# A change to a kernel

A Trainium2 kernel in Tile for eight cores. Each change is traced through the code before it is run; then its result is given, and at the end why.

## The inputs

From the reference program:

~~~python
D_MODEL = 1024
BATCH = 1
SEQ = 256
DEPTH = 2
GRID_W = 64
CTX_LEN = 256
N_EVEN = (DEPTH + 1) // 2
N_ODD = DEPTH // 2
EPS = 1e-6
CONV_CH = D_MODEL // 2
CONV_W = 3
NA_HEADS = 8
NA_HEAD_DIM = D_MODEL // 2 // NA_HEADS
NA_DIM = NA_HEADS * NA_HEAD_DIM
WIN_H = 8
WIN_W = 16
EVEN_IN = 3 * CONV_CH + 3 * NA_DIM
EVEN_OUT = CONV_CH + NA_DIM
RET_HEADS = 4
RET_QK_DIM = D_MODEL // RET_HEADS
RET_V_DIM = 2 * RET_QK_DIM
RET_CHUNK = 128
RET_QK = RET_HEADS * RET_QK_DIM
RET_V = RET_HEADS * RET_V_DIM
ODD_IN = 2 * RET_QK + 2 * RET_V
ROPE_BASE = 10000.0
N_GROUPS = 4
EXPERTS_PER_GROUP = 8
EXPERT_HIDDEN = D_MODEL // 4
TOP_K_IN_GROUP = 2
GROUP_HIDDEN = EXPERTS_PER_GROUP * EXPERT_HIDDEN
kernel_name = 'hybrid_dit_shortconv_natten_retnet_hmoe'
_drawn_inputs = setup_float32
def setup_float32(seed: int = 0) -> dict:
    key = jax.random.key(0)
    ks = jax.random.split(key, 24)
    f32 = jnp.float32
    D = D_MODEL
    def nrm(k, shape, s):
        return jax.random.normal(k, shape, f32) * s
    decay_base = -(5.0 + jnp.arange(RET_HEADS, dtype=f32)) * math.log(2.0)
    return {
        'x': nrm(ks[0], (BATCH, SEQ, D), 1.0),
        'c': nrm(ks[1], (BATCH, D), 1.0),
        'ctx': nrm(ks[2], (BATCH, CTX_LEN, D), 1.0),
        'c_ctx': nrm(ks[3], (D,), 1.0),
        'ada_w': nrm(ks[4], (DEPTH, D, 6 * D), 0.5 * D ** -0.5),
        'ada_b': nrm(ks[5], (DEPTH, 6 * D), 0.02),
        'norm1_g': 1.0 + nrm(ks[6], (DEPTH, D), 0.02),
        'norm2_g': 1.0 + nrm(ks[7], (DEPTH, D), 0.02),
        'w_in_e': nrm(ks[8], (N_EVEN, D, EVEN_IN), D ** -0.5),
        'conv_w': nrm(ks[9], (N_EVEN, CONV_W, CONV_CH), CONV_W ** -0.5),
        'na_rpb': nrm(ks[10], (N_EVEN, NA_HEADS, 2 * WIN_H - 1, 2 * WIN_W - 1), 0.1),
        'w_out_e': nrm(ks[11], (N_EVEN, EVEN_OUT, D), EVEN_OUT ** -0.5),
        'w_in_o': nrm(ks[12], (N_ODD, D, ODD_IN), D ** -0.5),
        'ret_decay_f': decay_base + nrm(ks[13], (N_ODD, RET_HEADS), 0.05),
        'ret_decay_b': decay_base + nrm(ks[14], (N_ODD, RET_HEADS), 0.05),
        'w_out_o': nrm(ks[15], (N_ODD, RET_V, D), RET_V ** -0.5),
        'router_gw': nrm(ks[16], (DEPTH, D, N_GROUPS), D ** -0.5),
        'router_gb': nrm(ks[17], (DEPTH, N_GROUPS), 0.01),
        'router_ew': nrm(ks[18], (DEPTH, D, N_GROUPS * EXPERTS_PER_GROUP), D ** -0.5),
        'router_eb': nrm(ks[19], (DEPTH, N_GROUPS * EXPERTS_PER_GROUP), 0.01),
        'moe_w1': nrm(ks[20], (DEPTH, N_GROUPS, D, GROUP_HIDDEN), D ** -0.5),
        'moe_w3': nrm(ks[21], (DEPTH, N_GROUPS, D, GROUP_HIDDEN), D ** -0.5),
        'moe_w2': nrm(ks[22], (DEPTH, N_GROUPS, GROUP_HIDDEN, D), EXPERT_HIDDEN ** -0.5),
        'final_g': 1.0 + nrm(ks[23], (D,), 0.02),
    }
def setup_float32(seed=0):
    import zlib
    import numpy as np
    out = dict(_drawn_inputs(seed))
    spreads = {}
    factors = {'norm1_g': 3.565,
     'norm2_g': 3.814,
     'na_rpb': 36.029,
     'router_gb': 27.945,
     'router_eb': 18.453,
     'final_g': 8.645}
    for name, (base, spread) in spreads.items():
        noise = np.random.default_rng([zlib.crc32(name.encode()), seed]).standard_normal(out[name].shape)
        drawn = base * np.exp(spread * noise) if base else spread * noise
        out[name] = jnp.asarray(drawn.astype(out[name].dtype))
    for name, factor in factors.items():
        out[name] = (out[name] * factor).astype(out[name].dtype)
    return out
def setup_inputs():
    return {k: jnp.asarray(v).astype(jnp.bfloat16) for k, v in setup_float32(0).items()}
~~~

## The kernel

This version passes the check below. Parts that the changes do not touch are left out, as marked.

~~~python
import contextlib
import numpy as np
import concourse.bass as bass
from concourse import mybir
F16 = mybir.dt.float16
BF = mybir.dt.bfloat16
F32 = mybir.dt.float32
I32 = mybir.dt.int32
ACT = mybir.ActivationFunctionType
OP = mybir.AluOpType
AX = mybir.AxisListType
GROUPS = [list(range(8))]
# ... lines 13 to 29 left out
def _consts():
# ... lines 31 to 72 left out
    off = {}
    cols = 0
    for n in order:
        off[n] = (cols, c[n].shape[1])
# ... lines 77 to 94 left out
    for row in range(34):
        bias = row >= 32
        hr = row - 32 if bias else row // 2 % 2
        sx = row % 2
        sel[row, 0] = (h == hr) & (((t >= 2) == (sx == 1)) | bias)
        for cc in range(2):
            sel[row, 1 + cc] = (q1 == 2 * hr + cc) & (sx == 0 or bias)
        sel[row, 3 + hr] = sx == 0 or bias
# ... lines 103 to 113 left out
    return arr, efb, off, f32, selr.reshape(34, 11 * 128).astype(np.float16)
def kernel(tc, ins, outs):
    nc = tc.nc
    arr, efb_np, off, f32arr, selr_np = _consts()
    d_c16 = nc.inline_tensor(arr, name="kc16")
# ... lines 119 to 121 left out
    SYNC = mybir.DependencyInfo(mybir.DependencyClass.Sync, mybir.DependencyReason.DATA)
    with (
        tc.sbuf_pool(name="wts", bufs=1) as wp,
# ... lines 125 to 127 left out
        tc.tile_pool(name="dr", bufs=1, space=bass.MemoryType.DRAM) as dp,
    ):
        def psum(shape, dt=F32):
            return pp.tile(shape, dt, name="ps", tag="ps")
        sp_pid = nc.sync.partition_id()
# ... lines 133 to 135 left out
        def load(out, in_, depth=3, after=None):
            d = nc.sync.dma_start(out=out, in_=in_)
            if depth and len(loads) >= depth:
                tc.add_manual_dep(d.ins, loads[-depth].ins.name, SYNC, reason="bounded prefetch")
            if after is not None:
                tc.add_manual_dep(d.ins, after.ins.name, SYNC, reason="behind the exchange")
            loads.append(d)
            return d
        c16 = wp.tile([128, arr.shape[1]], F16, name="c16")
        def K(n, lo=0, hi=None):
            o, w = off[n]
            return c16[:, o + lo : o + (w if hi is None else hi)]
# ... lines 148 to 151 left out
        region.enter_context(tc.manual_schedule(engines={ET.SP}))
        warmth = ap.tile([128, 1], F32, name="warmth")
        nc.vector.memset(warmth[:], 0.0)
        cvec = ap.tile([128, 2], BF, name="cvec")
        nc.sync.dma_start(out=cvec[:, 0:1], in_=ins["c"][0, :].rearrange("(p o) -> p o", o=1))
# ... lines 157 to 169 stand in the diff
        ada = wp.tile([128, 2, 6144], BF, name="ada", tag="A")
        adw = ins["ada_w"].rearrange("l p n -> p l n")
        load(ada[:, 0, 0:2048], adw[:, 0, 0:2048], depth=0)
        x_sb = ap.tile([128, 4, 1024], BF, name="x_sb", tag="X1")
        load(x_sb[:, 0:2], ins["x"][0].rearrange("(t p) d -> p t d", p=128), depth=0)
        nc.sync.dma_start(out=c16[:, 0:128], in_=d_c16[:, 0:128])
        bn = ap.tile([24, 128], BF, name="bn")
        nc.gpsimd.dma_start(out=bn[0:16], in_=ins["ada_b"][0, 0:2048].rearrange("(r p) -> r p", p=128))
        nc.gpsimd.dma_start(out=bn[16:24], in_=ins["norm1_g"][0].rearrange("(r p) -> r p", p=128))
        cw = ap.tile([128, 3], BF, name="cw")
        nc.vector.memset(cw[:], 0.0)
        nc.gpsimd.dma_start(out=cw[64:128], in_=ins["conv_w"][0].rearrange("j c -> c j"))
        wie = wp.tile([128, 8, 6, 64], BF, name="wie", tag="wie")
        wiev = ins["w_in_e"][0].rearrange("(k p) (s c) -> p k s c", p=128, s=6)
        def load_wie(dst, src, after=None):
            load(wie[:, :, dst, :], wiev[:, :, src, bass.ds(sp_pid * 64, 64)], depth=0, after=after)
# ... lines 186 to 189 left out
        def power(out, x, e, add=EPS):
            if add is not None:
                nc.vector.tensor_scalar(out=out, in0=x, scalar1=add, scalar2=None, op0=OP.add)
                x = out
            return nc.gpsimd.tensor_tensor(out, x, e[0 : out.shape[0], 0 : out.shape[1]], op=OP.pow)
        onesb = ap.tile([1, 128], BF, name="onesb")
        nc.vector.memset(onesb[:], 1.0)
        scv = ap.tile([128, 1], F32, name="scv")
        nc.vector.memset(scv[0:64], 0.125)
        nc.vector.memset(scv[64:128], 1.0)
        def warm0(n):
# ... lines 201 to 207 stand in the diff
        nc.vector.scalar_tensor_tensor(out=s2[:], in0=th_c[:], scalar=1.0, in1=cvec[:], op0=OP.add, op1=OP.mult)
        zs = ap.tile([128, 46], F16, name="zs")
        nc.vector.memset(zs[:], 0.0)
        nc.vector.tensor_scalar(out=zs[:, 22:24], in0=s2[:], scalar1=0.5, scalar2=None, op0=OP.mult)
# ... lines 212 to 224 stand in the diff
        nc.vector.tensor_copy(m0[:], p0[:].rearrange("p n s -> p (n s)"))
        m0a = ap.tile([128, 8, 32], F32, name="m0a")
# ... lines 227 to 249 stand in the diff
        rw = ap.tile([128, 2, 8, 36], BF, name="rw")
        rb = ap.tile([1, 2, 36], BF, name="rb")
        xo = ap.tile([128, 512], BF, name="xo")
        def small_loads(after):
            g = nc.gpsimd
            d = g.dma_start(out=selr[:].rearrange("p n f -> p (n f)"), in_=d_selr[:, :])
            tc.add_manual_dep(d.ins, after.ins.name, SYNC, reason="not urgent")
            with tc.issue_after(d.ins):
                for s, srct in enumerate((ins["x"], ins["ctx"])):
                    for h in range(2):
                        g.dma_start(
                            out=xo[64 * h + 32 * s : 64 * h + 32 * s + 32],
                            in_=srct[0].rearrange("(t p) d -> t p d", t=2)[:, bass.ds(pool_pid * 16, 16), 512 * h : 512 * h + 512],
                        )
                for n, src in enumerate((ins["norm2_g"][0], ins["norm1_g"][1], ins["norm2_g"][1], ins["final_g"][:])):
                    g.dma_start(out=ngr[2 * n : 2 * n + 2], in_=src.rearrange("(h f) -> h f", h=2))
        def small_loads2(after):
            g = nc.gpsimd
            d = g.dma_start(out=c32[:, 0:4].rearrange("p n f -> p (n f)"), in_=d_c32[:, 0:512])
            tc.add_manual_dep(d.ins, after.ins.name, SYNC, reason="not urgent")
            with tc.issue_after(d.ins):
                g.dma_start(
                    out=rw[:, :, :, 0:4].rearrange("p l k g -> p (l k) g"), in_=ins["router_gw"].rearrange("l (k p) g -> p (l k) g", p=128)
                )
# ... lines 274 to 279 stand in the diff
            g = nc.gpsimd
            d = g.dma_start(out=c16[:, NA:], in_=d_c16[:, NA:])
            tc.add_manual_dep(d.ins, after.ins.name, SYNC, reason="not urgent")
        def small_loads4(after):
            d = nc.gpsimd.dma_start(out=c32[:, 4:9].rearrange("p n f -> p (n f)"), in_=d_c32[:, 512:1152])
            tc.add_manual_dep(d.ins, after.ins.name, SYNC, reason="not urgent")
        w1, w3, w2 = {}, {}, {}
        def load_w13(l, hf, depth, after=None, which=(0, 1), half=(0, 1)):
            if l not in w1:
                w1[l] = wp.tile([128, 8, 1024], BF, name=f"w1_{l}", tag="w1")
                w3[l] = wp.tile([128, 8, 1024], BF, name=f"w3_{l}", tag="w3")
            cs = slice(512 * hf, 512 * hf + 512)
            for dst, src in [((w1[l], "moe_w1"), (w3[l], "moe_w3"))[i] for i in which]:
                v = ins[src][l, 0].rearrange("(k p) n -> p k n", p=128)
                for kh in half:
                    load(dst[:, 4 * kh : 4 * kh + 4, cs], v[:, 4 * kh : 4 * kh + 4, cs], depth, after)
        def load_w2(l, depth, after=None, which=range(4)):
            if l not in w2:
                w2[l] = wp.tile([128, 8, 1024], BF, name=f"w2_{l}", tag="w2")
            v = ins["moe_w2"][l, 0].rearrange("(k p) n -> p k n", p=128)
            for kh in which:
                load(w2[l][:, 2 * kh : 2 * kh + 2], v[:, 2 * kh : 2 * kh + 2], depth, after)
# ... lines 302 to 307 stand in the diff
                nc.scalar.activation(junk[:], x_sb[:, t], ACT.Square, scale=1.0 / 32, accum_out=ss0[:, t : t + 1])
            else:
                nc.vector.scalar_tensor_tensor(
                    out=junk[:], in0=x_sb[:, t], scalar=1.0 / 1024, in1=x_sb[:, t], op0=OP.mult, op1=OP.mult, accum_out=ss0[:, t : t + 1]
                )
        def rstd0(s):
            return power(rs0[:, 2 * s : 2 * s + 2], ss0[:, 2 * s : 2 * s + 2], mhalf)
        def diag(s):
            for t in (2 * s, 2 * s + 1):
# ... lines 317 to 323 stand in the diff
        bncol = ap.tile([128, 24], F32, name="bncol")
        nc.vector.tensor_copy(bncol[:], pbn[:])
        square(2)
        md = ap.tile([128, 2, 8, 2], F32, name="md")
        nc.vector.tensor_reduce(md[:].rearrange("p j k s -> p (j k s)"), m0a[:].rearrange("p r n -> p n r"), axis=AX.X, op=OP.add)
        nc.vector.tensor_tensor(
            md[:], md[:], bncol[:, 0:16].rearrange("p (j k) -> p j k", j=2).unsqueeze(3).to_broadcast([128, 2, 8, 2]), op=OP.add
        )
        nc.vector.scalar_tensor_tensor(
            out=md[:, 1], in0=md[:, 1], scalar=1.0,
            in1=bncol[:, 16:24].unsqueeze(2).to_broadcast([128, 8, 2]), op0=OP.add, op1=OP.mult,
# ... lines 335 to 352 left out
        def evac(s, k):
            o, i = hT[:, k, 256 * s : 256 * s + 256], pts[s][k // 2][:, k % 2]
            if k // 2 % 2 == 0:
                nc.vector.tensor_scalar(
                    out=o, in0=i, scalar1=md[:, 1, k, s : s + 1], scalar2=md[:, 0, k, s : s + 1], op0=OP.mult, op1=OP.add
# ... lines 358 to 362 left out
        rlast = rstd0(1)
# ... lines 364 to 368 left out
        warm0(2)
        project(0, 0)
        pts[1] = [psum([128, 2, 256]) for _ in range(4)]
        transpose_x(1)
        project(0, 1)
# ... lines 374 to 391 stand in the diff
        nc.vector.tensor_copy(kac, pg[1][:])
        project(1, 2)
        nc.scalar.copy(vax, pg[2][:])
        parts = {}
        def mod_matmuls(l, j0, j1, pm=None, part=None):
            n = 2 * (j1 - j0)
            if pm is None:
                pm = psum([2 * n, 512])
            for i in part or range(n):
                lo = 22 - 2 * i
                nc.tensor.matmul(
                    pm[:], lhsT=zs[:, lo : lo + 2 * n], rhs=ada[:, l, 1024 * j0 + 512 * i : 1024 * j0 + 512 * i + 512],
# ... lines 404 to 406 left out
        def mod_part(l, j0, j1, pm=None):
            n = 2 * (j1 - j0)
            if pm is None:
                pm = mod_matmuls(l, j0, j1)
            ms = ap.tile([2 * n, 512], F16, name=f"ms{l}{j0}", tag={(0, 2): "ms", (1, 0): "qkr", (1, 3): "at"}[l, j0])
            nc.scalar.copy(ms[:], pm[:])
            return ms
        def mod_tile(l, j0, j1, tag, after=None):
            n = 2 * (j1 - j0)
            p = ap.tile([34, j1 - j0, 512], F16, name=f"parts{l}{j0}", tag=tag)
            d = nc.gpsimd.dma_start(
                out=p[32:34], in_=ins["ada_b"][l, 1024 * j0 : 1024 * j1].rearrange("(j h f) -> h j f", h=2, f=512)
            )
            if after is not None:
                tc.add_manual_dep(d.ins, after.ins.name, SYNC, reason="behind the exchange")
# ... lines 422 to 442 left out
        for t in order:
# ... lines 444 to 447 left out
            if t < 2:
                nc.tensor.matmul(sc[t][:, 0:256], lhsT=K("flip"), rhs=biasm[:, t], start=False, stop=True)
        v_sb = ap.tile([128, 4, 64], F16, name="v_sb")
        pv = psum([128, 4, 64], F16)
        for t in range(4):
            nc.tensor.transpose(pv[:, t], vax[0:64, 128 * t : 128 * t + 128], K("ident")[0:64, 0:64])
        mod_matmuls(0, 2, 6, pm0, range(2, 8))
        for t in order:
            nk = 512 if t < 2 else 256
            nmx = tp.tile([128, 1], F32, name="nmx", bufs=4)
            nc.vector.tensor_reduce(nmx[:], sc[t][:, 0:nk], axis=AX.X, op=OP.max, negate=True)
            pe[t] = pes[t // 2][:, t % 2]
            ssum[t] = tp.tile([128, 1], F32, name="ssum", bufs=4)
# ... lines 461 to 467 stand in the diff
        def reduce_scatter(pieces):
            with tc.collective(replica_groups=GROUPS, shared_outs=[d for d, _ in pieces], sems=len(pieces)) as cc:
                incs = []
                for n, (dst, src) in enumerate(pieces):
                    incs.append(
                        cc.remote_dma_broadcast_einops(dst, src, remote_sem=cc.sems[n], rearrange="R (S a) n -> S (R a) n")
                    )
                trig = cc.last_trigger
                for n, (dst, _) in enumerate(pieces):
                    cc.wait_inc(cc.sems[n], incs[n], acquire=[dst])
            return trig
# ... lines 479 to 486 left out
        def normalize(t):
            nk = 512 if t < 2 else 256
            nc.vector.reciprocal(ssum[t][:], ssum[t][:])
            nc.vector.tensor_scalar(out=pe[t][:, 0:nk], in0=pe[t][:, 0:nk], scalar1=ssum[t][:], scalar2=None, op0=OP.mult)
        def transpose_p(t):
            k0 = 0 if t < 2 else 256
            pt = psum([128, 4, 128], F16)
            for kt in range(k0 // 128, 4):
                nc.tensor.transpose(pt[:, kt], pe[t][:, 128 * kt - k0 : 128 * kt - k0 + 128], K("ident"))
# ... lines 496 to 502 left out
        def mix_out(s):
            for t in (2 * s, 2 * s + 1):
                for hf in range(2):
                    pw = psum([128, 512])
                    nc.tensor.matmul(pw[:], lhsT=yT[:, 128 * t : 128 * t + 128], rhs=woe[:, 512 * hf : 512 * hf + 512], start=True, stop=True)
                    (nc.scalar.copy if hf else nc.vector.tensor_copy)(rsA[:, t, 512 * hf : 512 * hf + 512], pw[:])
        def gate_conv(s):
            nc.vector.tensor_tensor(yT[64:128, 256 * s : 256 * s + 256], pzc[64:128, s], qab[64:128, 256 * s : 256 * s + 256], op=OP.mult)
# ... lines 511 to 532 left out
        for i in range(3):
            load(ada[:, 1, 2048 * i : 2048 * i + 2048], adw[:, 1, 2048 * i : 2048 * i + 2048])
# ... lines 535 to 581 left out
        def warm(n):
            pm = psum([128, 512]) if n else None
            for _ in range(n):
                tc.keep_in_program_order(nc.tensor.matmul(pm[:], lhsT=K("ident"), rhs=c16[:, 0:512], start=True, stop=True))
        def own_sum(py, recv, tiles, NQ, sel=None, first=True, part=None, tmajor=False):
# ... lines 587 to 597 left out
        def residual(recv, tiles, g, xprev, nm):
            x = ap.tile([128, 512], F32, name=nm)
            sq = tp.tile([128, 2], F32, name="sq")
            pys = [psum([128, 256]) for _ in range(2)]
            for c in range(2):
                own_sum(pys[c], recv, tiles[0:2], 2, part=slice(256 * c, 256 * c + 256))
            for c in range(2):
                cs = slice(256 * c, 256 * c + 256)
                py = pys[c]
                own_sum(py, recv, tiles[2:4], 2, part=cs, first=False)
                t1 = tp.tile([128, 256], F32, name="t1", tag="f1")
                tc.keep_in_program_order(nc.vector.tensor_tensor(t1[:], py[:], g[:, cs], op=OP.mult))
                tc.keep_in_program_order(nc.vector.tensor_tensor(x[:, cs], t1[:], xprev[:, cs], op=OP.add))
                junk = tp.tile([128, 256], F16, name="junk3", tag="junk")
                nc.scalar.activation(junk[:], x[:, cs], ACT.Square, accum_out=sq[:, c : c + 1])
            return x, sq
        def shift_logits(l, shift, T, hTo=None):
            sb = ap.tile([16 * T, 36], F32, name=f"sb{l}", tag="sb")
            nc.scalar.copy(sb[:], router_logits(l, shift, T, True, hTo)[:])
# ... lines 617 to 622 left out
        def router_logits(l, h, T, bias, hTo=None):
            NT, NC_ = 16 * T, T
            if hTo is None:
                hTo = rows_T(h)
                warm(l)
# ... lines 628 to 632 left out
            if bias:
                nc.tensor.matmul(lg[:], lhsT=onesb[0:1, 0:NT], rhs=rb[:, l], start=False, stop=True)
# ... lines 635 to 637 left out
        def norm_mod(x, pair, gain, shift, out, sq=None, waiting=None, early=None, late=None, hot=0):
            W = x.shape[1]
            if sq is None:
                junk = tp.tile([128, W], F16, name="junk3", tag="junk")
                sq = tp.tile([128, 1], F32, name="sq1")
                nc.scalar.activation(junk[:], x[:], ACT.Square, accum_out=sq[:])
            n = sq.shape[1]
            if waiting is not None:
                waiting()
            pq = psum([128, 1])
            for i in range(n):
                nc.tensor.matmul(pq[:], lhsT=c32[:, pair], rhs=sq[:, i : i + 1], start=(i == 0), stop=(i == n - 1))
            rstd = tp.tile([128, 1], F32, name="rstd")
            if shift is not None or out is None:
                xg = tp.tile([128, W], F16, name="xg", tag="f2")
                nc.vector.tensor_tensor(xg[:], x[:], gain[:], op=OP.mult)
            pows.append(power(rstd[:], pq[:], mhalf))
            warm(hot)
            if early is not None:
                early(xg)
            if out is None:
                return xg, rstd
            if shift is None:
                nc.vector.scalar_tensor_tensor(out=out[:], in0=x[:], scalar=rstd[:], in1=gain[:], op0=OP.mult, op1=OP.mult)
            else:
                fixed(nc.vector.scalar_tensor_tensor(out=out[:], in0=xg[:], scalar=rstd[:], in1=shift[:], op0=OP.mult, op1=OP.add))
                if late is not None:
                    late(rstd)
        def gather_rows(dst, src):
            with tc.collective(replica_groups=GROUPS, shared_outs=[dst], sems=1) as cc:
                inc = cc.remote_dma_broadcast_einops(
                    dst, src, remote_sem=cc.sems[0], repeat="R (m a) f -> S (R a) (m f)", sizes={"a": 16}
                )
                trig = cc.last_trigger
                cc.wait_inc(cc.sems[0], inc, acquire=[dst])
            return trig
        def transposed(h):
            NC_ = h.shape[1] // 128
            pt = psum([128, NC_, 128], F16)
# ... lines 677 to 683 stand in the diff
            h = ap.tile([128, W], F16, name=f"h{l}", tag="hrow")
            lgp = []
            def scaled(rstd):
                lgs = tp.tile([NT, 36], F32, name="lgs", bufs=1)
                nc.vector.scalar_tensor_tensor(out=lgs[:], in0=lgp[0][:], scalar=rstd[0:NT], in1=rows[f"sb{l}"][:], op0=OP.mult, op1=OP.add)
                lgp.append(lgs)
            def route(gts):
# ... lines 691 to 697 left out
                nc.vector.tensor_scalar(out=pen[:], in0=gl, scalar1=ngm[:], scalar2=1e30, op0=OP.add, op1=OP.mult)
                nc.vector.tensor_tensor(
                    msk[:].rearrange("p (g e) -> p g e", g=4), el.rearrange("p (g e) -> p g e", g=4),
                    pen[:].unsqueeze(2).to_broadcast([NT, 4, 8]), op=OP.add,
                )
                nc.scalar.activation(ge[:], gl, ACT.Exp, bias=ngm[:], accum_out=gs[:])
                routing()
                nc.vector.max(top[:], msk[:])
                nc.vector.tensor_scalar(out=nm1[:], in0=top[:, 0:1], scalar1=-1.0, scalar2=None, op0=OP.mult)
                nc.scalar.activation(ex[:], msk[:], ACT.Exp, bias=nm1[:])
                nc.vector.tensor_scalar(out=rg[:], in0=gs[:], scalar1=2.0, scalar2=None, op0=OP.mult)
                nc.vector.reciprocal(rg[:], rg[:])
                nc.vector.scalar_tensor_tensor(
                    out=exs[:], in0=msk[:], scalar=top[:, 1:2], in1=ex[:], op0=OP.is_ge, op1=OP.mult, accum_out=den[:]
                )
                nc.vector.reciprocal(den[:], den[:])
                nc.vector.tensor_scalar(out=gts[:], in0=exs[:], scalar1=den[:], scalar2=rg[:], op0=OP.mult, op1=OP.mult)
            norm_mod(
                x, 0 if l == 0 else 1, gain, shift, h, sq, rows2_late if l else rows0_late,
                lambda xg: lgp.append(router_logits(l, xg, T, False)), scaled, hot=2 * l,
            )
            if mid is not None:
                mid()
            PW = W // NP
            hall = ap.tile([128, NP, NQ, T, PW], F16, name=f"hall{l}", tag="X1")
            gall = ap.tile([128, T, 32], F16, name=f"gall{l}")
            gts = tp.tile([NT, 32], F16, name="gts")
            with tc.collective(replica_groups=GROUPS, shared_outs=[hall[:, p] for p in range(NP)] + [gall[:]], sems=NP + 1) as cc:
# ... lines 726 to 732 left out
                trig = send(0)
                if after_hall is not None and NP == 1:
                    after_hall(trig)
                route(gts)
                inc1 = cc.remote_dma_broadcast_einops(
                    gall[:], gts[:], remote_sem=cc.sems[NP], repeat="R (t a) f -> S (R a) t f", sizes={"a": 16}
                )
                trig = cc.last_trigger
                if after_hall is not None and NP > 1:
                    after_hall(trig)
                for p in range(1, NP):
                    send(p)
                cc.wait_inc(cc.sems[NP], inc1, acquire=[gall[:]])
                for p in range(NP):
                    cc.wait_inc(cc.sems[p], incs[p], acquire=[hall[:, p]])
            if after_gates is not None:
                after_gates(trig)
            gm = ap.tile([128, T, 4], F16, name=f"gm{l}")
            gmx = tp.tile([128, T], F32, name="gmx")
            nc.vector.tensor_reduce(gmx[:], gall[:, :, bass.ds(dve_pid * 4, 4)], axis=AX.X, op=OP.max)
            sel = tp.tile([128, T], F16, name="sel")
            nsel = tp.tile([128, T], F32, name="nsel")
            nc.vector.tensor_scalar(out=sel[:], in0=gmx[:], scalar1=0.0, scalar2=None, op0=OP.is_gt)
            nc.vector.tensor_scalar(out=nsel[:], in0=gmx[:], scalar1=0.0, scalar2=4096.0, op0=OP.is_le, op1=OP.mult)
            pos = psum([128, T])
            nc.tensor.matmul(pos[:], lhsT=K("tri"), rhs=sel[:], start=True, stop=False)
            for t in range(T - 1):
                nc.tensor.matmul(
                    pos[:, t + 1 :], lhsT=ones16[:], rhs=sel[:, t : t + 1].to_broadcast([128, T - 1 - t]), start=False, stop=(t == T - 2)
# ... lines 762 to 768 left out
            def gathered(C, oh):
                hg = ap.tile([128, 8, C], F16, name="hg", tag="hg")
                c4 = 4 // NQ if NP > 1 else 0
                for k4 in range(2):
# ... lines 773 to 783 left out
                    if NP > 1:
                        dst, src = hg[:].rearrange("d (q p c) n -> d p q c n", q=NQ, p=NP)[:, k4], ph[:].rearrange("d (q c) n -> d q c n", q=NQ)
                    else:
                        dst, src = hg[:, 4 * k4 : 4 * k4 + 4], ph[:]
                    (nc.scalar.copy if k4 else nc.vector.tensor_copy)(dst, src)
                return hg
            def scattered(C, oh, tag):
                po = psum([128, T, 128], F16)
                for t in range(T):
                    nc.tensor.transpose(po[0:C, t], oh[:, t], K("ident"))
                ohT = ap.tile([128, T, 128], F16, name="ohT", tag=tag)
                nc.vector.tensor_copy(ohT[0:C], po[0:C])
                return ohT
            def second_more(C, hid, ohT):
                y = ap.tile([128, 1024], F16, name="y", tag="y")
                for hf in range(2):
                    py = psum([128, 512])
                    for m in range(8):
                        nc.tensor.matmul(
                            py[0:C], lhsT=hid[:, m], rhs=w2[l][:, m, 512 * hf : 512 * hf + 512], start=(m == 0), stop=(m == 7)
                        )
                    yo = y[0:C, 512 * hf : 512 * hf + 512]
                    if l:
                        nc.vector.tensor_tensor(yo, py[0:C], rows["g2f"][0:C, hf], op=OP.mult)
                    else:
                        (nc.scalar.copy if hf else nc.vector.tensor_copy)(yo, py[0:C])
                for t in range(T):
                    for hf in range(2):
                        psc = psum([128, 512])
                        nc.tensor.matmul(psc[:], lhsT=ohT[0:C, t], rhs=y[0:C, 512 * hf : 512 * hf + 512], start=True, stop=True)
                        dst = part[:, t, 512 * hf : 512 * hf + 512]
                        nc.vector.tensor_tensor(dst, psc[:], dst, op=OP.add)
            def second_main(hid, ohT):
                y = ap.tile([128, 1024], F16, name="y", tag="y")
                py = [psum([128, 256]) for _ in range(4)]
                def products(q, ms):
                    for m in ms:
                        nc.tensor.matmul(
                            py[q][0:C], lhsT=hid[:, m], rhs=w2[l][:, m, 256 * q : 256 * q + 256], start=(m == 0), stop=(m == 7)
                        )
                def take(q):
                    yo = y[0:C, 256 * q : 256 * q + 256]
                    if l:
                        nc.vector.tensor_tensor(yo, py[q][0:C], rows["g2f"][0:C, q // 2, 256 * (q % 2) : 256 * (q % 2) + 256], op=OP.mult)
                    else:
                        (nc.scalar.copy if q % 2 else nc.vector.tensor_copy)(yo, py[q][0:C])
                def scatter(q):
                    for t in range(0, T, 2):
                        psc = psum([128, 2, 256])
                        for tt in range(2):
                            nc.tensor.matmul(
                                psc[:, tt], lhsT=ohT[0:C, t + tt], rhs=y[0:C, 256 * q : 256 * q + 256], start=True, stop=True
                            )
                        act = (t == 2) if T == 4 else q < 3
# ... lines 838 to 846 left out
            def main_block():
                oh = tp.tile([128, T, C], F16, name="oh", tag="oh")
                for t in range(T):
                    nc.vector.tensor_scalar(
                        out=oh[:, t], in0=K("iota", 0, C), scalar1=posm[:, t : t + 1], scalar2=None, op0=OP.is_equal
                    )
                cnt = tp.tile([128, 1], F32, name="cnt")
                nc.vector.tensor_reduce(cnt[:], pcnt[:], axis=AX.X, op=OP.add)
                cnti = ap.tile([128, 1], I32, name=f"cnti{l}")
                nc.vector.tensor_copy(cnti[:], cnt[:])
                hg = gathered(C, oh)
                pgs = psum([4, C])
                for t in range(T):
                    nc.tensor.matmul(pgs[:], lhsT=gm[:, t], rhs=oh[:, t], start=(t == 0), stop=(t == T - 1))
                gs4 = tp.tile([4, C], F16, name="gs4", bufs=1)
                nc.vector.tensor_copy(gs4[:], pgs[:])
                ohT = scattered(C, oh, "ohT")
                pgt = psum([128, 4, C])
                for e in range(4):
# ... lines 866 to 871 stand in the diff
                    for w, p in ((w1[l], p1), (w3[l], p3)):
                        for mi in range(4):
                            m = 4 * g + mi
                            for k in range(8):
                                nc.tensor.matmul(
                                    p[:, mi], lhsT=w[:, k, 128 * m : 128 * m + 128], rhs=hg[:, k], start=(k == 0), stop=(k == 7)
                                )
                    th = tp.tile([128, 4, C], F32, name="th", tag="f1")
                    nc.scalar.activation(th[:], p1[:], ACT.Tanh, scale=0.5)
                    uu = tp.tile([128, 4, C], F32, name="uu", tag="f2")
                    nc.vector.scalar_tensor_tensor(out=uu[:], in0=th[:], scalar=1.0, in1=p1[:], op0=OP.add, op1=OP.mult)
                    vv = tp.tile([128, 2, 2, C], F32, name="vv", tag="f3")
                    nc.vector.tensor_tensor(
                        vv[:], p3[:].rearrange("p (e m) c -> p e m c", e=2),
                        gb[:, 2 * g : 2 * g + 2].unsqueeze(2).to_broadcast([128, 2, 2, C]), op=OP.mult,
                    )
                    nc.vector.tensor_tensor(hid[:, 4 * g : 4 * g + 4], uu[:], vv[:].rearrange("p e m c -> p (e m) c"), op=OP.mult)
                if before_second is not None:
                    before_second()
                second_main(hid, ohT)
                return cnti
            def more_block(base):
                oh = tp.tile([128, T, 128], F16, name="oh", tag="oh")
                for t in range(T):
                    nc.vector.tensor_scalar(
                        out=oh[:, t], in0=K("iota"), scalar1=base[:], scalar2=posm[:, t : t + 1], op0=OP.add, op1=OP.is_equal
                    )
                nc.vector.tensor_scalar(out=base[:], in0=base[:], scalar1=128.0, scalar2=None, op0=OP.add)
                hg = gathered(128, oh)
                pgt = psum([128, 4])
                for t in range(T):
                    nc.tensor.matmul(pgt[:], lhsT=oh[:, t], rhs=gm[:, t], start=(t == 0), stop=(t == T - 1))
# ... lines 904 to 906 left out
                for hf in range(2):
# ... lines 908 to 913 left out
                    nc.scalar.activation(th[:], p1[:], ACT.Tanh, scale=0.5)
                    uu = tp.tile([128, 512], F32, name="uu", tag="f2")
                    nc.vector.scalar_tensor_tensor(out=uu[:], in0=th[:], scalar=1.0, in1=p1[:], op0=OP.add, op1=OP.mult)
                    for e in range(2):
                        es = slice(256 * e, 256 * e + 256)
                        nc.vector.scalar_tensor_tensor(
                            out=hr[:, 512 * hf + 256 * e : 512 * hf + 256 * e + 256], in0=p3[:, es],
                            scalar=gt[:, 2 * hf + e : 2 * hf + e + 1], in1=uu[:, es], op0=OP.mult, op1=OP.mult,
# ... lines 922 to 924 left out
                for m in range(8):
                    nc.tensor.transpose(ph[:, m], hr[:, 128 * m : 128 * m + 128], K("ident"))
# ... lines 927 to 930 left out
            nc.gpsimd.memset(base[:], float(C))
            creg = nc.values_load(cnti[0:1, 0:1], min_val=0, max_val=128 * T)
            with tc.If(creg > C):
                with tc.For_i(C, creg, 128):
                    more_block(base)
            recv = ap.tile([128, T, 1024], F16, name=f"recv{l}", tag="V")
            trig = reduce_scatter([(flat(recv[:]), flat(part[:]))])
            return recv, trig
        sh2r = plain_row(0, 3, "sh2r")
        gn2 = gain_row(0, 4, 0, "gn2")
        g1r = plain_row(0, 2, "g1r")
        warm(4)
        shT = rows_T(sh2r, True)
        region.close()
        x1, sq1 = residual(rdA, ((2, False), (3, False), (0, False), (1, True)), g1r, xo, "x1")
        rows = {}
        ms1 = {}
        def rows0_late():
            rows["g2r"] = plain_row(0, 5, "g2r")
            rows["sb0"] = shift_logits(0, sh2r, 4, shT)
            warm(3)
        def rows2_late():
            rows["fin"] = norm_row(3, ap)
            warm(1)
        def while_routing1():
            rows["g2f"] = rows_full(5, "g2f", "g2f")
            warm(11)
        def while_routing0():
            ms1[0] = mod_matmuls(1, 0, 3)
            ms1[3] = mod_matmuls(1, 3, 6)
# ... lines 961 to 966 stand in the diff
            for sx in range(2):
                dtmp = tp.tile([128, 2, 256], F32, name="dtmp", tag="f3")
                dm = dmat[:, 2 * sx : 2 * sx + 2]
                nc.scalar.activation(dtmp[:], efv[:, 0, sx], ACT.Exp, scale=lgd[:, 0:1])
                nc.scalar.activation(dm, efv[:, 1, sx], ACT.Exp, scale=lgd[:, 1:2])
                nc.gpsimd.tensor_tensor(dm, dm, dtmp[:], op=OP.add if sx else OP.mult)
            for jt in range(2):
                d = dmat[:, jt, 128 * jt : 128 * jt + 128]
                nc.gpsimd.tensor_tensor(d, d, K("ident"), op=OP.add)
# ... lines 976 to 981 left out
        def after_gates0(trig):
            mod_gather1(trig)
            load_w2(0, 3, trig)
            big = wp.tile([128, 12288], BF, name="big", tag="A")
            L1["wio"] = wio = big[:, 0:8192].rearrange("p (k s c) -> p k s c", k=8, s=4)
            L1["woo"] = woo = big[:, 8192:10240].rearrange("p (k n) -> p k n", k=2)
            L1["efb"] = efb = big[:, 10240:12288].bitcast(F16)
            wiov = ins["w_in_o"][0].rearrange("(k p) n -> p k n", p=128)
            load(efb, d_efb[:, :], 3)
# ... lines 991 to 997 stand in the diff
        small_loads3(trig)
        sh1b = plain_row(1, 0, "sh1r")
        gn1b = gain_row(1, 1, 1, "gn1")
        sh2b = plain_row(1, 3, "sh2q", "q")
        gn2b = gain_row(1, 4, 2, "gn2q", "q")
        warm(4)
        shT = rows_T(sh2b, True)
        warm(2)
        rows["sb1"] = shift_logits(1, sh2b, 2, shT)
        wio, woo, dmat = L1["wio"], L1["woo"], L1["dmat"]
        warm(2)
        x2, sq2 = residual(recv, ((0, False), (1, False), (2, False), (3, True)), rows["g2r"], x1, "x2")
        xg1, rstd1 = norm_mod(x2, 0, gn1b, None, None, sq2, lambda: warm(3), hot=6)
        dg1 = ap.tile([128, 128], F16, name="dg1")
        nc.vector.tensor_scalar(out=dg1[:], in0=K("ident"), scalar1=rstd1[:], scalar2=None, op0=OP.mult)
        pt = psum([128, 4, 128])
        for c in range(4):
            cs = slice(128 * c, 128 * c + 128)
            nc.tensor.matmul(pt[:, c], lhsT=sh1b[:, cs], rhs=K("ident"), start=True, stop=False)
# ... lines 1017 to 1023 left out
        with tc.collective(replica_groups=GROUPS, shared_outs=[hTx, hTc], sems=2) as cc:
            for n, (dst, src) in enumerate(((hTx, h1o[0]), (hTc, h1o[1]))):
                inc = cc.remote_dma_broadcast_einops(
                    dst, src[:].rearrange("p t a k -> p (t a k)"), remote_sem=cc.sems[n], repeat="R p f -> S p R f"
                )
            trig = cc.last_trigger
# ... lines 1030 to 1032 left out
        warm(7)
        wog = woo.bitcast(F16)
        for k in range(2):
            for hf in range(2):
                cs = slice(512 * hf, 512 * hf + 512)
                nc.vector.tensor_tensor(wog[:, k, cs], woo[:, k, cs], g1f[:, hf], op=OP.mult)
# ... lines 1039 to 1041 left out
        small_loads4(trig)
# ... lines 1043 to 1049 left out
        qkr = ap.tile([128, 2, 2, 256], F16, name="qkr", tag="qkr")
# ... lines 1051 to 1059 left out
        def rope(dt):
            psw = psum([128, 2, 256])
            nc.tensor.matmul(psw[:].rearrange("p s n -> p (s n)"), lhsT=K("swap"), rhs=qk[:, dt], start=True, stop=True)
            ra = tp.tile([128, 2, 256], F32, name="ra", tag="f1")
            rb_ = tp.tile([128, 2, 256], F32, name="rb_", tag="f2")
            cosv = K("cos", 256 * dt, 256 * dt + 256).unsqueeze(1).to_broadcast([128, 2, 256])
            sinv = K("sin", 256 * dt, 256 * dt + 256).unsqueeze(1).to_broadcast([128, 2, 256])
            nc.vector.tensor_tensor(ra[:], qk[:, dt].rearrange("p (s n) -> p s n", s=2), cosv, op=OP.mult)
            nc.vector.tensor_tensor(rb_[:], psw[:], sinv, op=OP.mult)
            nc.vector.tensor_tensor(qkr[:, dt], ra[:], rb_[:], op=OP.add)
# ... lines 1070 to 1174 left out
        recv, _ = moe(1, 2, px, None, gn2b, sh2b, 96, 1, None, lambda: nc.scalar.copy(x3[:], px3[:]), while_routing1)
# ... lines 1176 to 1179 left out
        own_sum(px, recv, ((0, False), (1, True)), 4, first=False, tmajor=True)
# ... lines 1181 to 1198 left out
~~~

## The check

Each version is built for the chip and then run in the instruction-level simulator with its race detector on. The run must end, and the outputs must be finite and agree with the reference within bounds. A version can fail by a data race, a semaphore race, a deadlock, NaN or inf, wrong values, a read of memory that it has not written, or a refusal by the build. The simulator fills memory that was never written with NaN and refuses most reads of bytes that still belong to an earlier tile. Tile gives a tile its slot at its first write; tiles of one tag take their slots in the order in which the code first writes them, while other ready work may be reordered; a deadlock over slots is found when the kernel is built.

## Change 1, to the kernel above

~~~diff
--- before.py
+++ after.py
@@ -157,13 +157,11 @@
         nc.sync.dma_start(out=cvec[:, 1:2], in_=ins["c_ctx"][:].rearrange("(p o) -> p o", o=1))
         rpb_s = ap.tile([15, 128], BF, name="rpb_s")
         nc.vector.memset(rpb_s[:], 0.0)
-        nc.scalar.dma_start(out=rpb_s[:, 48:79], in_=ins["na_rpb"][0, 0])
+        nc.gpsimd.dma_start(out=rpb_s[:, 48:79], in_=ins["na_rpb"][0, 0])
         dec = ap.tile([1, 2], BF, name="dec")
-        nc.scalar.dma_start(out=dec[:, 0:1], in_=ins["ret_decay_f"][0:1, 0:1])
-        nc.scalar.dma_start(out=dec[:, 1:2], in_=ins["ret_decay_b"][0:1, 0:1])
         rpb_d = dp.tile([15, 128], BF, name="rpb_d")
         u = ap.tile([128, 2, 258], F16, name="u", tag="u2")
-        nc.gpsimd.memset(u[:], 0.0)
+        nc.vector.memset(u[:], 0.0)
         ones16 = ap.tile([128, 128], F16, name="ones16")
         nc.vector.memset(ones16[:], 1.0)
         nc.scalar.activation(warmth[:], warmth[:], ACT.Tanh)
@@ -201,7 +199,7 @@
             pm = psum([128, 512])
             for _ in range(n):
                 nc.tensor.matmul(pm[:], lhsT=ones16[:], rhs=u[:].rearrange("p s n -> p (s n)")[:, 0:512], start=True, stop=True)
-        warm0(8)
+        warm0(7)
         th_c = ap.tile([128, 2], F32, name="th_c")
         nc.scalar.activation(th_c[:], cvec[:], ACT.Tanh, scale=0.5)
         s2 = ap.tile([128, 2], F32, name="s2")
@@ -212,13 +210,6 @@
         p0 = psum([128, 16, 2])
         for n in range(16):
             p0_last = nc.tensor.matmul(p0[:, n], lhsT=ada[:, 0, 128 * n : 128 * n + 128], rhs=zs[:, 22:24], start=True, stop=True)
-        pdec = psum([128, 2])
-        nc.tensor.matmul(pdec[:], lhsT=onesb[:], rhs=dec[:], start=True, stop=True)
-        lgd = ap.tile([128, 2], F32, name="lgd")
-        nc.scalar.activation(lgd[:], pdec[:], ACT.Exp)
-        nc.vector.tensor_scalar(out=lgd[:], in0=lgd[:], scalar1=-1.0, scalar2=1.0, op0=OP.mult, op1=OP.add)
-        nc.scalar.activation(lgd[:], lgd[:], ACT.Ln)
-        nc.scalar.activation(warmth[:], warmth[:], ACT.Exp)
         warm0(5)
         load(x_sb[:, 2:4], ins["ctx"][0].rearrange("(t p) d -> p t d", p=128), depth=0, after=p0_last)
         m0 = ap.tile([128, 32], F32, name="m0")
@@ -227,23 +218,9 @@
         with tc.collective(replica_groups=GROUPS, shared_outs=[m0a[:]], sems=1) as cc:
             inc = cc.remote_dma_broadcast_einops(m0a[:], m0[:], remote_sem=cc.sems[0], repeat="R p f -> S p R f")
             cc.wait_inc(cc.sems[0], inc, acquire=[m0a[:]])
-        nc.gpsimd.dma_start(out=rpb_d[:, :], in_=rpb_s[:])
         for dst, src in ((0, 3), (1, 0), (2, 4), (3, 1), (4, 5), (5, 2)):
             load_wie(dst, src)
         NA = off["swap"][0]
-        nc.sync.dma_start(out=c16[:, 128:NA], in_=d_c16[:, 128:NA])
-        bias0 = ap.tile([128, 2, 4, 64], BF, name="bias0", tag="qkr")
-        for qt in range(2):
-            for q2 in range(2):
-                row = 7 - 2 * qt - q2
-                src = rpb_d[row : row + 4, :]
-                v = bass.AP(tensor=src.tensor, offset=src.offset, ap=[[1, 64], [128, 4], [1, 64]])
-                nc.sync.dma_start(out=bias0[64 * q2 : 64 * q2 + 64, qt], in_=v)
-        for i in range(2):
-            load(ada[:, 0, 2048 + 2048 * i : 4096 + 2048 * i], adw[:, 0, 2048 + 2048 * i : 4096 + 2048 * i])
-        woe = wp.tile([128, 1024], BF, name="woe")
-        load(woe[0:64], ins["w_out_e"][0, bass.ds(sp_pid * 64 + 512, 64), :])
-        load(woe[64:128], ins["w_out_e"][0, bass.ds(sp_pid * 64, 64), :])
         selr = ap.tile([34, 11, 128], F16, name="selr")
         c32 = wp.tile([128, 9, 128], F32, name="c32")
         ngr = ap.tile([8, 512], BF, name="ngr")
@@ -274,6 +251,8 @@
                 g.dma_start(
                     out=rw[:, :, :, 4:36].rearrange("p l k g -> p (l k) g"), in_=ins["router_ew"].rearrange("l (k p) g -> p (l k) g", p=128)
                 )
+                g.dma_start(out=dec[:, 0:1], in_=ins["ret_decay_f"][0:1, 0:1])
+                g.dma_start(out=dec[:, 1:2], in_=ins["ret_decay_b"][0:1, 0:1])
                 g.dma_start(out=rb[:, :, 0:4], in_=ins["router_gb"][:, :].unsqueeze(0))
                 g.dma_start(out=rb[:, :, 4:36], in_=ins["router_eb"][:, :].unsqueeze(0))
         def small_loads3(after):
@@ -302,6 +281,9 @@
         ss0 = ap.tile([128, 4], F32, name="ss0")
         rs0 = ap.tile([128, 4], F32, name="rs0")
         dg = ap.tile([128, 4, 128], F16, name="dg")
+        def after_pool(first, op):
+            tc.add_manual_dep(op.ins, first.ins.name, SYNC, reason="not urgent")
+            return op
         def square(t):
             junk = tp.tile([128, 1024], F16, name="junk")
             if t % 2 == 0:
@@ -317,7 +299,22 @@
                 nc.vector.tensor_scalar(out=dg[:, t], in0=K("ident"), scalar1=rs0[:, t : t + 1], scalar2=None, op0=OP.mult)
         square(0)
         square(1)
-        rstd0(0)
+        rfirst = rstd0(0)
+        after_pool(rfirst, nc.gpsimd.dma_start(out=rpb_d[:, :], in_=rpb_s[:]))
+        NA = off["swap"][0]
+        nc.sync.dma_start(out=c16[:, 128:NA], in_=d_c16[:, 128:NA])
+        bias0 = ap.tile([128, 2, 4, 64], BF, name="bias0", tag="qkr")
+        for qt in range(2):
+            for q2 in range(2):
+                row = 7 - 2 * qt - q2
+                src = rpb_d[row : row + 4, :]
+                v = bass.AP(tensor=src.tensor, offset=src.offset, ap=[[1, 64], [128, 4], [1, 64]])
+                nc.sync.dma_start(out=bias0[64 * q2 : 64 * q2 + 64, qt], in_=v)
+        for i in range(2):
+            load(ada[:, 0, 2048 + 2048 * i : 4096 + 2048 * i], adw[:, 0, 2048 + 2048 * i : 4096 + 2048 * i])
+        woe = wp.tile([128, 1024], BF, name="woe")
+        load(woe[0:64], ins["w_out_e"][0, bass.ds(sp_pid * 64 + 512, 64), :])
+        load(woe[64:128], ins["w_out_e"][0, bass.ds(sp_pid * 64, 64), :])
         pbn = psum([128, 24])
         nc.tensor.matmul(pbn[:], lhsT=bn[:], rhs=K("ident")[0:24, 0:24], start=True, stop=True)
         warm0(7)
@@ -374,18 +371,19 @@
         for k in (0, 2, 1, 3, 4, 6, 5, 7):
             evac(1, k)
         project(0, 2)
-        small_loads(rlast)
-        small_loads2(rlast)
         dcw = ap.tile([128, 3, 128], F16, name="dcw")
-        nc.gpsimd.tensor_tensor(
+        dcwi = nc.gpsimd.tensor_tensor(
             dcw[:], K("ident").unsqueeze(1).to_broadcast([128, 3, 128]), cw[:].unsqueeze(2).to_broadcast([128, 3, 128]), op=OP.mult
         )
+        after_pool(rlast, dcwi)
         qka = ap.tile([128, 2, 512], F16, name="qka", tag="at")
         vyt = ap.tile([128, 2, 512], F16, name="vyt", tag="v1")
         qab, kac, vax, yT = qka[:, 0], qka[:, 1], vyt[:, 0], vyt[:, 1]
         biasm = ap.tile([128, 2, 256], F16, name="biasm", tag="sg")
         for qt in range(2):
-            nc.gpsimd.tensor_tensor(biasm[:, qt], bias0[:, qt].rearrange("p r c -> p (r c)"), K("nmask"), op=OP.add)
+            blast = after_pool(rlast, nc.gpsimd.tensor_tensor(biasm[:, qt], bias0[:, qt].rearrange("p r c -> p (r c)"), K("nmask"), op=OP.add))
+        small_loads(blast)
+        small_loads2(blast)
         project(1, 0)
         nc.scalar.activation(qab, pg[0][:], ACT.Copy, scale=scv[:])
         project(1, 1)
@@ -461,7 +459,7 @@
             nc.scalar.activation(pe[t][:, 0:nk], sc[t][:, 0:nk], ACT.Exp, bias=nmx[:], accum_out=ssum[t][:])
             if t == 3:
                 nc.scalar.copy(v_sb[:], pv[:])
-        nc.gpsimd.tensor_tensor(
+        nc.vector.tensor_tensor(
             u[64:128, :, 1:257], kac[64:128].rearrange("p (s n) -> p s n", s=2), vax[64:128].rearrange("p (s n) -> p s n", s=2), op=OP.mult
         )
         parts02, n02 = mod_tile(0, 2, 6, "X3")
@@ -677,7 +675,7 @@
             for c in range(NC_):
                 nc.tensor.transpose(pt[:, c], h[:, 128 * c : 128 * c + 128], K("ident"))
             return pt
-        def moe(l, T, x, sq, gain, shift, C, NP, after_gates=None, mid=None, routing=lambda: warm(9), after_hall=None, before_second=None):
+        def moe(l, T, x, sq, gain, shift, C, NP, after_gates=None, mid=None, routing=lambda: warm(9), after_hall=None, before_second=None, during_first=None):
             NT, NQ = 16 * T, 8 // T
             W = 1024 // NQ
             NC_ = W // 128
@@ -866,6 +864,8 @@
                     nc.tensor.matmul(pgt[:, e], lhsT=K("ident", e, e + 1)[0:4].to_broadcast([4, 128]), rhs=gs4[:], start=True, stop=True)
                 gb = ap.tile([128, 4, C], F16, name="gb", tag="gb")
                 nc.scalar.copy(gb[:], pgt[:])
+                if during_first is not None:
+                    during_first()
                 hid = ap.tile([128, 8, C], F16, name="hid", tag="hid")
                 for g in range(2):
                     p1, p3 = psum([128, 4, C]), psum([128, 4, C])
@@ -961,6 +961,14 @@
             warm(3)
         def after_hall0(trig):
             load_w13(0, 1, 3, trig)
+        lgd = ap.tile([128, 2], F32, name="lgd")
+        def rates():
+            pdec = psum([128, 2])
+            nc.tensor.matmul(pdec[:], lhsT=onesb[:], rhs=dec[:], start=True, stop=True)
+            nc.scalar.activation(lgd[:], pdec[:], ACT.Exp)
+            nc.vector.tensor_scalar(out=lgd[:], in0=lgd[:], scalar1=-1.0, scalar2=1.0, op0=OP.mult, op1=OP.add)
+            nc.scalar.activation(lgd[:], lgd[:], ACT.Ln)
+            nc.scalar.activation(warmth[:], warmth[:], ACT.Tanh)
         def decays():
             L1["dmat"] = dmat = ap.tile([128, 4, 256], F32, name="dmat", tag="P4")
             efv = L1["efb"].rearrange("p (d s j i) -> p d s j i", d=2, s=2, j=2)
@@ -991,7 +999,7 @@
             hp = sp_pid // 2
             for sct, o in enumerate((hp * 256, hp * 256 + 1024, sp_pid * 256 + 2048, sp_pid * 256 + 4096)):
                 load(wio[:, :, sct, :], wiov[:, :, bass.ds(o, 256)], 3)
-        recv, trig = moe(0, 4, x1, sq1, gn2, sh2r, 128, 2, after_gates0, None, while_routing0, after_hall0, decays)
+        recv, trig = moe(0, 4, x1, sq1, gn2, sh2r, 128, 2, after_gates0, None, while_routing0, after_hall0, decays, rates)
         load_w13(1, 0, 3, evacs[-1], (0,))
         load_w13(1, 0, 3, None, (1,), (0,))
         load(L1["woo"], ins["w_out_o"][0].rearrange("(k p) n -> p k n", p=128), 3)
~~~

### Trace

1. The hunks in order.
   - The `rpb_s` load moves from the scalar queue to the gpsimd queue. The two `dec` loads leave this place. The `u` memset moves from gpsimd to vector.
   - `warm0(8)` becomes `warm0(7)`.
   - The `pdec`/`lgd` block and an Exp on `warmth` are removed here, which drops one use of PSUM tag `ps`.
   - The `rpb_d` store, the `c16[:, 128:NA]` load, `bias0`, two `ada` loads and `woe` are removed from before the small-load definitions.
   - The `dec` loads are added inside `small_loads2`.
   - `after_pool` is defined.
   - After `rstd0(0)`, the removed block reappears, with the `rpb_d` store behind `rfirst`.
   - `small_loads` and `small_loads2` move behind `blast`. `dcw` and `biasm` gain an edge from `rlast`.
   - The gated product into `u` moves from gpsimd to vector.
   - `moe` gains `during_first`, called after `gb`.
   - `rates()` is defined with `lgd`, and passed for layer 0.

2. `rpb_s`: `nc.vector.memset(rpb_s[:], 0.0)` precedes the DMA into columns 48:79. Source `ins["na_rpb"][0, 0]` has shape (15, 31), and 79-48 = 31. The dtype is BF on both sides. Tile orders the memset, the load and the later `rpb_d` store by their shared bytes. A plain DMA on the Pool queue is legal, so this closes.

3. `u` memset on vector: F16, 2·258 = 516 elements, in SBUF. `warm0` reads `u` as rhs, and the memset is written earlier in the code, so the dependency is tracked. The later product writes `u[64:128, :, 1:257]` from `kac[64:128]` and `vax[64:128]`. Both inputs start at partition 64, so the Trainium skill's hang clause for VectorE, two SBUF inputs starting in different quadrants, is not met. Shapes are 64×2×256 on all three. `kac` and `vax` are slices of `qka` and `vyt`, written by `tensor_copy` and `nc.scalar.copy` above. Closed.

4. `rpb_d` moved: does any reader come before the new store? The only printed readers are the `bias0` DMAs, which now follow the store in the code. `rpb_d` is a DRAM tile, so Tile tracks the write and the hand-built AP over `src.tensor`. The row span is unchanged: row = 7-2qt-q2 takes 7, 6, 5, 4. The greatest element is at row 7+3 = 10, offset 63+63 = 126 past its start, which is inside 128. The AP's first dimension steps one element over 64 partitions, on the DRAM side. Legal.

5. `c16[:, 128:NA]` moved: who reads those columns between the old and new places? `K("ident")` is used in `diag` and in the `pbn` matmul. The first load covers `c16[:, 0:128]`, and the name order is left out. In the old place the load came before `square(0)`; in the new one it comes before `pbn`. The code between holds `load` helpers, `square(0)`, `square(1)` and `rstd0(0)`. `power` reads `mhalf`, whose definition lies in unprinted lines. `mhalf` is passed as `e` with partition and column slicing, like a separate tile. The squares read only `x_sb`. No printed read falls in the gap.

6. `NA = off["swap"][0]` is now assigned twice. It remains before `small_loads3`, and the value is the same.

7. SP order. `tc.manual_schedule(engines={ET.SP})` makes SP issue in code order until `region.close()`. The `bias0` DMAs wait on the `rpb_d` store, which waits on `rfirst` on Pool. Can SP's wait close a cycle? `rfirst` is a power over `ss0[:, 0:2]`, from `square(0)` and `square(1)`, which read `x_sb[:, 0:2]`, loaded by SP much earlier at depth 0. Nothing there needs a later SP entry. `wie` loads and `load(x_sb[:, 2:4])` precede the block too. So SP stalls a while, then proceeds.

8. The `load` history: `loads[-depth]` with depth 3. The moved `ada` and `woe` calls still follow the `wie` calls in the list, and the lines between the old and new places define helpers but run no `load`. The list order is the same as before.

9. `bias0` uses tag `"qkr"`, shared with `ms{l}{j0}` for (1, 0) and with `qkr`. Both of those are first written later in the code, so the order of first writes holds. `biasm` reads `bias0` before those.

10. Pool ordering. `dcwi` and both `biasm` adds get an edge from `rlast`, which is `rstd0(1)` on Pool, called before `project(0, 0)`. Then `small_loads(blast)` issues behind `blast`. Cycle? `biasm` needs `bias0` and `K("nmask")` on SP, both issued without need of the small loads. The small loads feed `selr`, `xo`, `ngr`, `c32`, `rw`, `dec`, `rb`, all of which have their printed readers later: `c32` in `norm_mod`, `rw` and `rb` in `router_logits`. Lines 374-442 partly left out show no printed reader of `selr` before these calls, and a reader after them simply waits.

11. `after_pool(first, op)` uses `op.ins` and `first.ins`. `rstd0` returns `power(...)`, which returns the `tensor_tensor` handle. `rlast` was already used as `after.ins.name`. `blast` keeps the last loop value, since `after_pool` returns `op`. Closed.

12. `dec`: the tile is `[1, 2]`, first written now in `small_loads2`, called during layer 0's projections. The only reader is `rates()`, much later. Does `issue_after(d.ins)` cover it? The two DMAs are on Pool behind `d`, and complete under tracked semaphores before the matmul reads. Written before read.

13. `rates()` engines: the matmul takes `lhsT=onesb` (1×128) and `rhs=dec` (1×2), both BF, output 128×2 F32. The operands are the same as in the removed block. `onesb` is memset early and still live, since `router_logits` uses it. `pdec` takes one `ps` slot between `gb`'s copy and `p1, p3`. Can the slot block? At that point `pgt`, `pgs` and `po` all have their readers issued; `pdec` is released by the Exp. `p1` and `p3` come after. `ms1[0]` and `ms1[3]` from `while_routing0` hold two `ps` slots until `mod_gather1` in `after_gates0`, which is called before the main block. The number of `ps` slots is left out, but `pdec` is one transient tile, while `second_main` afterwards holds four `py` and `psc`. So no cycle follows.

14. `lgd` readers: `decays()` uses `scale=lgd[:, 0:1]` and is passed as `before_second`, called after the `for g` loop. `during_first` runs before that loop, so `lgd` is written first. `efv` and `dmat` are as before. Does any unprinted line read `lgd` earlier? The printed lines show none. The closure: `rates` captures `lgd`, defined just above it; `decays` reads it from the enclosing function. For layer 1 `during_first` is None.

15. Values of `lgd`: exp(decay), about 2^-5 = 0.031 for head 0, then 1-0.031 = 0.969, then Ln is about -0.032. In-place vector and scalar steps are ordered by Tile. The table switches cost time only. `warmth` gets Tanh in place of Exp, on a tile memset to 0, finite.

16. `warm0(7)` only drops a matmul overwriting scratch PSUM. Two `dec` DMAs landing in columns 0 and 1 are disjoint.

17. Weighing: no fault is met. The riskiest new access is the SP wait of `bias0` on an `rpb_d` store gated by `rfirst`, closed by `x_sb[:, 0:2]` being loaded before it. Next is `lgd`, closed by `during_first()` standing before `before_second()`. The forecast is a pass, with some doubt left by the unseen lines.

Verdict before the run: it passes the check (chance of passing: 85 in 100).

### Result

The version passed the check.

## Why change 1 passed

A near version produced NaN or inf:

~~~text
concourse.bass_interp.WorkerFailure: Worker process crashed during simulation: 1 (exit code 1), 2 (exit code 1), 3 (exit code 1), 4 (exit code 1), 5 (exit code 1), 6 (exit code 1), 7 (exit code 1), 8 (exit code 1)
Worker 1 raised bass_rust.NonfiniteError: rpb_d_128 has 16384 nan elements, 100%
(The other workers' errors are in this exception's `raised`, and on stderr.)
~~~

From that version to this one:

~~~diff
--- before.py
+++ after.py
@@ -222,17 +222,4 @@
             load_wie(dst, src)
         NA = off["swap"][0]
-        nc.sync.dma_start(out=c16[:, 128:NA], in_=d_c16[:, 128:NA])
-        bias0 = ap.tile([128, 2, 4, 64], BF, name="bias0", tag="qkr")
-        for qt in range(2):
-            for q2 in range(2):
-                row = 7 - 2 * qt - q2
-                src = rpb_d[row : row + 4, :]
-                v = bass.AP(tensor=src.tensor, offset=src.offset, ap=[[1, 64], [128, 4], [1, 64]])
-                nc.sync.dma_start(out=bias0[64 * q2 : 64 * q2 + 64, qt], in_=v)
-        for i in range(2):
-            load(ada[:, 0, 2048 + 2048 * i : 4096 + 2048 * i], adw[:, 0, 2048 + 2048 * i : 4096 + 2048 * i])
-        woe = wp.tile([128, 1024], BF, name="woe")
-        load(woe[0:64], ins["w_out_e"][0, bass.ds(sp_pid * 64 + 512, 64), :])
-        load(woe[64:128], ins["w_out_e"][0, bass.ds(sp_pid * 64, 64), :])
         selr = ap.tile([34, 11, 128], F16, name="selr")
         c32 = wp.tile([128, 9, 128], F32, name="c32")
@@ -315,4 +302,18 @@
         rfirst = rstd0(0)
         after_pool(rfirst, nc.gpsimd.dma_start(out=rpb_d[:, :], in_=rpb_s[:]))
+        NA = off["swap"][0]
+        nc.sync.dma_start(out=c16[:, 128:NA], in_=d_c16[:, 128:NA])
+        bias0 = ap.tile([128, 2, 4, 64], BF, name="bias0", tag="qkr")
+        for qt in range(2):
+            for q2 in range(2):
+                row = 7 - 2 * qt - q2
+                src = rpb_d[row : row + 4, :]
+                v = bass.AP(tensor=src.tensor, offset=src.offset, ap=[[1, 64], [128, 4], [1, 64]])
+                nc.sync.dma_start(out=bias0[64 * q2 : 64 * q2 + 64, qt], in_=v)
+        for i in range(2):
+            load(ada[:, 0, 2048 + 2048 * i : 4096 + 2048 * i], adw[:, 0, 2048 + 2048 * i : 4096 + 2048 * i])
+        woe = wp.tile([128, 1024], BF, name="woe")
+        load(woe[0:64], ins["w_out_e"][0, bass.ds(sp_pid * 64 + 512, 64), :])
+        load(woe[64:128], ins["w_out_e"][0, bass.ds(sp_pid * 64, 64), :])
         pbn = psum([128, 24])
         nc.tensor.matmul(pbn[:], lhsT=bn[:], rhs=K("ident")[0:24, 0:24], start=True, stop=True)
~~~

The easiest place to break was the `rpb_d` round trip. `rpb_s` is staged to DRAM by the gpsimd DMA into `rpb_d[:, :]`, and four `bias0` DMAs read it back. The change holds that store behind the first `power` (`after_pool(rfirst, ...)`), so it now stands after `rstd0(0)` in the code. Tile derives a read-after-write edge only from accesses already traced; a read traced before the write has no producer to wait for. This version therefore moves the whole read-back block below the store, and each `src = rpb_d[row : row + 4, :]` then waits for it.

The near version had the same store line but left the `bias0` loop above it. Its DMAs read a DRAM tile nothing had yet written, and the simulator reported `rpb_d_128 has 16384 nan elements, 100%`. The count likely names one read: 64·4·64 = 16384.

The later SP issue closes no cycle: `rfirst` needs `ss0[:, 0:2]` from `x_sb[:, 0:2]`, loaded by SP earlier. The other moved inputs also precede their readers: `dec` is loaded in `small_loads2`, and `rates()` runs through `during_first()` before `before_second()` calls `decays`, which reads `lgd`.

On a chip. No chip run of this version is shown, and a pass in the simulator leaves that open.

The trace in hindsight. The forecast was right. Step 4 decided it: it asked whether any reader of `rpb_d` stands before the moved store and found the `bias0` DMAs after it, exactly what the near version lacked. Its bounds hold: last row 7+3 = 10 of 15, last column 63+63 = 126 of 128. Step 7 correctly closed the SP wait.

Step 14's "`efv` and `dmat` are as before" is sound in the printed lines. One clause of step 10 is too strong: it says that all the small loads have their printed readers later, but no reader of `selr`, `ngr` or `rw` is printed. Step 5 on `mhalf` and the order of constants in `c16`, step 10 on readers of `selr`, and step 13 on the number of `ps` slots rested on left-out lines; the pass settles these as far as the check goes, the slots at the build.

To carry over. When a DMA that fills a DRAM scratch tile is moved later in Tile code, check that every read-back of that tile is written after it, since a read traced first gets no dependency on the store.
